# A change to a kernel

A Trainium2 kernel in raw Bass. Each change is traced through the code before it is run; then its result is given, and at the end why.

## The inputs

From the reference program:

~~~python
D_MODEL = 1024
BATCH = 1
SEQ = 256
DEPTH = 2
GRID_W = 64
CTX_LEN = 256
EPS = 1e-6
ROPE_BASE = 10000.0
ATTN_BLOCK = 128
A_HEADS = 4
A_DK = 128
A_DV = 128
A_WIDTH = A_HEADS * A_DK
HGRN_CHUNK = 16
B_HEADS = 4
B_HALF = 64
B_DV = 2 * B_HALF
B_WIDTH = B_HEADS * B_DV
EVEN_IN = 5 * A_WIDTH + 3 * B_WIDTH
C_HEADS = 16
C_KV_HEADS = 4
C_HEAD_DIM = 64
C_WINDOW = 128
ODD_IN = (C_HEADS + 2 * C_KV_HEADS) * C_HEAD_DIM
N_EXPERTS = 16
N_GROUPS = 4
EXPERTS_PER_GROUP = N_EXPERTS // N_GROUPS
TOP_K = 2
D_EXPERT = 1024
MOE_BLOCK = 128
N_EVEN = (DEPTH + 1) // 2
N_ODD = DEPTH // 2
F32 = jnp.float32
DEPTH_2 = 1
F_GROUP_W = 128
F_WIDTH = D_MODEL // 2
F_GROUPS = F_WIDTH // F_GROUP_W
D_INNER = (3 * D_MODEL) // 2
SSD_HEAD_DIM = 64
SSD_HEADS = D_INNER // SSD_HEAD_DIM
SSD_GROUPS = 4
D_STATE = 128
CONV_W = 3
CHUNK = 128
CONV_CH = D_INNER + 2 * SSD_GROUPS * D_STATE
N_BRANCH = 2
P_IN = F_WIDTH + D_INNER + CONV_CH + 2 * SSD_HEADS + N_BRANCH * D_MODEL
EC_FACTOR = 2
def setup_inputs(seed=0):
    out = dict(first_inputs(seed))
    for name, value in second_inputs(seed + 1).items():
        if name != "x":
            out[name + "_2"] = value
    return out
def setup_inputs(seed=0):
    import zlib
    import numpy as np
    out = dict(_drawn_inputs(seed))
    spreads = {}
    factors = {'hgrn_lb_logits': 3.872,
     'hgrn_onorm_g': 3.215,
     'swa_sink': 8.0,
     'norm_ffn_post_2': 4.029,
     'd_skip_2': 2.953}
    for name, (base, spread) in spreads.items():
        noise = np.random.default_rng([zlib.crc32(name.encode()), seed]).standard_normal(out[name].shape)
        drawn = base * np.exp(spread * noise) if base else spread * noise
        out[name] = __import__('jax').numpy.asarray(drawn.astype(out[name].dtype))
    for name, factor in factors.items():
        out[name] = (out[name] * factor).astype(out[name].dtype)
    return out
~~~

## The kernel

This version passes the check below. Parts that the changes do not touch are left out, as marked.

~~~python
import math
import numpy as np
import concourse.bass as bass
from concourse import mybir
P = 128
D = 1024
NS = 5
SLOT = 8 * 512
F32 = mybir.dt.float32
U32 = mybir.dt.uint32
I32 = mybir.dt.int32
F32R = mybir.dt.float32r
# ... lines 13 to 18 left out
C_ID, C_LE, C_LT, C_GE, C_COS, C_SIN, C_ROT, C_NF, C_NB = 0, 128, 256, 384, 512, 768, 1024, 1152, 1280
# ... lines 20 to 76 left out
        self.sem, self.base, self.step = sem, base, step
# ... lines 78 to 82 left out
    def new(self, name, by, step=1):
# ... lines 84 to 92 left out
    def retire(self, total, *sigs):
        for s in sigs:
            self.idle[s.by].append((s.sem, s.base + s.step * total))
class Steps:
    def __init__(self, eng, sem):
        self.eng, self.sem, self.n = eng, sem, 0
# ... lines 99 to 107 left out
class Pieces:
# ... lines 109 to 111 left out
    def add(self, key, src, by, k=8, width=512):
# ... lines 113 to 116 left out
    def place(self, slots, start, end, extra=(), once=(), first=0, going=None):
# ... lines 118 to 122 left out
        for n in range(start, end):
# ... lines 124 to 135 left out
def program(nc, I, out):
    pe, dve, act, pool, sp = nc.tensor, nc.vector, nc.scalar, nc.gpsimd, nc.sync
    S = Signals(nc)
# ... lines 139 to 164 left out
    KC = fixed("KC", C_KEEP + 7)[:, 0:C_KEEP]
# ... lines 166 to 176 left out
    ident = KC[:, C_ID:C_ID + P]
# ... lines 178 to 199 left out
    def mm(o, l, r, start, stop, **kw):
        return pe.matmul(o, l, r, start=start, stop=stop, **kw)
# ... lines 202 to 277 left out
        s, (_, _, k, width) = W.slot[n], W.rows[n]
# ... lines 279 to 307 left out
    def sync_pieces(start, end):
        for n in range(start, end):
# ... lines 310 to 313 left out
            elif before is not None:
# ... lines 315 to 318 left out
    class Cut:
# ... lines 320 to 329 left out
        def scalar(self, i):
# ... lines 331 to 336 left out
            act.copy(self.bufs[i % len(self.bufs)][0], w).then_inc(self.high.sem, 1)
        def vector(self, i):
# ... lines 339 to 343 left out
            dve.tensor_tensor(low, w, high.bitcast(F32), ALU.subtract).then_inc(self.low.sem, 1)
# ... lines 345 to 356 left out
        def tensor(self, i, outs, parts, q, first, last):
            h, l = (two(a) for a in self.bufs[i % len(self.bufs)])
            pe.wait_ge(*self.low(self.first + i))
            for o, (th, tl) in zip(outs, parts):
                for c in range(2):
# ... lines 362 to 364 left out
                    end = mm(o, tl(2 * q + c), h[:, c, :], False, e_)
            end.then_inc(self.done.sem, 1)
        def tensor_row(self, i, outs, parts, k):
# ... lines 368 to 373 left out
            for j, o in enumerate(outs):
                end = mm(o, xl, h[:, j, :], False, k == 7)
            end.then_inc(self.done.sem, 1)
# ... lines 377 to 380 left out
    def normed(chunks, shift, scale, U, HT, rs, squares, there=(), mod_there=()):
# ... lines 382 to 390 left out
        def of_bank(t):
            r = groups[t // 4]
            for j in range(2):
                k = 2 * (t % 4) + j
                yield (HT[:, k, 256 * r:256 * r + 256], bank(t)[:, 256 * j:256 * j + 256],
                       MT[:, k, scale + r:scale + r + 1], MT[:, k, shift + r:shift + r + 1])
        class stage:
# ... lines 398 to 444 left out
            def tensor_mod():
                for s in mod_there:
                    pe.wait_ge(*s)
                for k in range(8):
                    last = pe.transpose(bank(7)[:, 12 * k:12 * k + 12], MOD[:, k * P:(k + 1) * P], ident[0:12, 0:12])
                last.then_inc(mod_turned.sem, 1)
            def tensor_turn(banks):
                for t in banks:
# ... lines 453 to 458 left out
                    for j in range(2):
                        k = 2 * (t % 4) + j
                        for c in range(2):
                            last = pe.transpose(bank(t)[:, 256 * j + c * P:256 * j + (c + 1) * P],
                                                U[:, 2 * r + c, k * P:(k + 1) * P], ident)
# ... lines 464 to 480 left out
    def to_all(src, n):
        return to_row(src).to_broadcast([P, n])
    h4 = lambda a: a.rearrange("p (h t) -> p h t", h=4)
# ... lines 484 to 508 left out
        _, _, bias, gains, _, _, h = MODS[u]
        _, GB, br = mod_tiles(u)
# ... lines 511 to 522 left out
    def mod_tensor(u):
        tag, half, _, _, _, js, h = MODS[u]
        sums, _, br = mod_tiles(u)
        groups, whole = mod_banks(u)
        for j in js:
# ... lines 528 to 536 left out
            yield
# ... lines 538 to 546 left out
        yield
    def mod_vector(u):
        tag, _, _, _, dst, js, h = MODS[u]
        sums, GB, _ = mod_tiles(u)
        for _ in js:
            yield
# ... lines 553 to 558 left out
        yield
    def mod_scalar(u):
        _, _, _, _, dst, js, h = MODS[u]
        _, GB, _ = mod_tiles(u)
        for _ in js:
            yield
        act.wait_ge(*mod_done(u))
        act.dma_start(dst[:, 512 * h:512 * h + 512], GB).then_inc(mod_out.sem, 16)
        yield
    def all_of(g):
        for _ in g:
# ... lines 570 to 590 left out
    def front_tensor():
        pe.wait_ge(*c_in(3))
        pe.wait_ge(*consts_in(0))
        pe.transpose(bank(7)[:, 0:32], c_rows, ident[0:32, 0:32]).then_inc(c_turned.sem, 1)
# ... lines 595 to 661 left out
    def part_scalar(HT, HP, q):
        sl = slice(2 * q, 2 * q + 2)
        act.copy(HP[0][:, sl, :], HT[:, sl, :]).then_inc(part_high.sem, 1)
    def part_vector(HT, HP, q):
        sl = slice(2 * q, 2 * q + 2)
        dve.wait_ge(*part_high(q))
        dve.tensor_tensor(HP[1][:, sl, :], HT[:, sl, :], HP[0][:, sl, :].bitcast(F32), ALU.subtract).then_inc(part_low.sem, 1)
    def project_a_scalar():
# ... lines 670 to 677 left out
        for n in range(3):
# ... lines 679 to 687 left out
            if n == 0:
                act.wait_ge(*lb_taken(1))
                act.activation(lg, lg, ACT.Exp).then_inc(lb_exped.sem, 1)
# ... lines 691 to 694 left out
    def project_a_vector():
# ... lines 696 to 721 left out
        for n in range(3):
# ... lines 723 to 726 left out
            if n == 0:
                vs.settle(dve.tensor_tensor(t8, lg[:, 0:8], lg[:, 8:16], ALU.max))
                vs.settle(dve.tensor_tensor(t8, t8, lg[:, 16:24], ALU.max))
                dve.tensor_tensor(l3, l3, t8.unsqueeze(1).to_broadcast([P, 3, 8]), ALU.subtract).then_inc(lb_taken.sem, 1)
# ... lines 731 to 746 left out
    def project_a_tensor():
# ... lines 748 to 750 left out
        pe.transpose(bank(7)[:, 0:24], lbr[0:24, :], ident[0:24, 0:24]).then_inc(lb_turned.sem, 1)
# ... lines 752 to 769 left out
        meet(eng)
    S.retire(1, ht_out, lb_turned, q_taken, lb_made, lb_exped)
    S.retire(2, f_taken, lb_taken, forgotten, logged, chain_set)
    S.retire(4, v_taken, part_high, part_low)
    O = chunked(room("O", 2048, 9984), 4)
    hgrn_tiles = [[room("hgrn", 512, 13568 + 4096 * d + 512 * i) for i in range(8)] for d in range(2)]
    near_blocks = [room("near_blocks", P, 21760 + P * d) for d in range(2)]
    small_top[0] = keep_small
    ets = [small(4), small(4)]
    cleared = S.new("cleared", "pool")
    recur = []
    for d in range(2):
        recur.append({n: S.new(f"{n}_{d}", by) for by, names in (
            ("dve", ("diff", "weighed", "gathered", "grown", "o_taken", "left", "keyed", "s_taken")),
            ("act", ("end_exp", "exped", "grow_exp", "left_exp", "t_taken", "placed", "assembled")),
            ("pe", ("scored", "o_made", "t_made", "s_made"))) for n in names})
    def chunk_order(d):
        return ((2, 3, 0, 1), (3, 2, 1, 0))[d]
    def hgrn_bank(d, k):
        return bank(3 * d + k % 3)
    def halves(d):
        return (1, 0) if d == 0 else (0, 1)
    def level_bank(d, step, l):
# ... lines 793 to 833 stand in the diff
                    mask4 = lv[:, o_:o_ + 32].unsqueeze(1).to_broadcast([P, 4, 32])
                    b = level_bank(d, step, l)[:, 0:P]
                    dve.wait_ge(*R["scored"](8 * step + l))
                    if l == 2:
                        dve.wait_ge(*lv_in(0))
                        if step:
                            dve.wait_ge(*R["assembled"](step - 1))
                        ins = dve.tensor_tensor(h4(near_), h4(b), mask4, ALU.mult)
                    else:
# ... lines 843 to 883 stand in the diff
        def place_far(step):
            b = h4(level_bank(d, step, 0))
            act.wait_ge(*R["scored"](8 * step + 1))
            if step:
                act.wait_ge(*R["o_made"](step - 1))
            else:
                act.wait_ge(*cleared(d))
            for at, n in ((0, 64), (0, 32), (64, 32)):
                s_, t_ = slice(at + n * ks, at + n * ks + n), slice(at + n * qs, at + n * qs + n)
# ... lines 893 to 917 stand in the diff
                ins = act.copy(h4(A_)[sl, :, sl], h4(near_blocks[d])[sl, :, :])
            ins.then_inc(R["assembled"].sem, 1)
# ... lines 920 to 939 stand in the diff
                    l = i - 1
                    if l > 4:
                        pe.wait_ge(*R["gathered"](6 * step + l - 5))
# ... lines 943 to 952 stand in the diff
                    if l < 2:
                        n = 64 >> l
                        for at in range(0, P, 2 * n):
                            s_, t_ = slice(at + n * ks, at + n * ks + n), slice(at + n * qs, at + n * qs + n)
                            for h in range(4):
                                last = mm(h4(b)[s_, h, t_], h4(kl)[:, h, s_], h4(ql)[:, h, t_], True, True)
                    else:
                        for h in range(4):
                            for j in range(4):
                                sl = slice(32 * j, 32 * j + 32)
# ... lines 963 to 986 stand in the diff
                last = mm(b[:, h, :], h4(tA)[:, h, :], V[:, c, h * P:(h + 1) * P], True, True)
            last.then_inc(R["s_made"].sem, 1)
            yield
    def mods(one, us, turns=1):
        for u in us:
            for _ in one(u):
                for _ in range(turns):
                    yield
    def hgrn_gpsimd():
        after_meeting(pool, 1)
        for d in range(2):
            pool.memset(hgrn_tiles[d][5], 0.0).then_inc(cleared.sem, 1)
        for u in range(2, 6):
            mod_gpsimd(u)
    hgrn_gpsimd()
    in_turns(hgrn_tensor(0), hgrn_tensor(1), mods(mod_tensor, range(2, 6), turns=2))
    in_turns(hgrn_vector(0), hgrn_vector(1), mods(mod_vector, range(2, 6), turns=2))
    in_turns(hgrn_scalar(0), hgrn_scalar(1), mods(mod_scalar, range(2, 6), turns=2))
    for eng in (pe, act, dve):
# ... lines 1006 to 1017 stand in the diff
    small_top[0] = keep_small
    ss = small(16)
    ht_in, mod_back = S.new("ht_in", "act_q", 16), S.new("mod_back", "pool_q", 16)
    x_back = S.new("x_back", "act_q", 16)
    sq_summed, sq_rooted = S.new("o_squared", "dve"), S.new("o_rooted", "act")
    def onorm_scalar():
        act.dma_start(HT.rearrange("p c t -> p (c t)"), HD).then_inc(ht_in.sem, 16)
        act.dma_start(X[:, 0:2, :], I["x"][0].rearrange("(c p) d -> p c d", p=P)).then_inc(x_back.sem, 16)
        act.dma_start(X[:, 2:4, :], I["ctx"][0].rearrange("(c p) d -> p c d", p=P)).then_inc(x_back.sem, 16)
        act.wait_ge(*mod_out(3))
        ready_table(ACT.Sqrt)
        act.wait_ge(*sq_summed(0))
        act.activation(ss, ss, ACT.Sqrt).then_inc(sq_rooted.sem, 1)
    def onorm_vector():
        squares = hgrn_tiles[1]
        for c in allc:
            vs.add(dve.tensor_tensor(squares[c], O[:, c, :], O[:, c, :], ALU.mult))
        dve.wait_ge(*vs.now)
        for c in allc:
            vs.add(dve.tensor_reduce(ss[:, 4 * c:4 * c + 4], h4(squares[c]), AX.X, ALU.add))
        dve.wait_ge(*vs.now)
        dve.tensor_scalar(ss, ss, 1.0 / 128, EPS, ALU.mult, ALU.add).then_inc(sq_summed.sem, 1)
        dve.wait_ge(*sq_rooted(0))
        vs.settle(dve.reciprocal(ss, ss))
        dve.wait_ge(*on_in(0))
        for c in allc:
            for h in range(4):
                sl = slice(h * P, (h + 1) * P)
                dve.scalar_tensor_tensor(out=G[:, c, sl], in0=O[:, c, sl], scalar=ss[:, 4 * c + h:4 * c + h + 1], in1=on,
# ... lines 1047 to 1060 left out
    hm = h4
# ... lines 1062 to 1067 left out
    lam4, sub, lt, l2, lam = small(256), small(128), small(128), small(2), small(1)
# ... lines 1069 to 1076 left out
    def project_b_gpsimd():
# ... lines 1078 to 1082 left out
        for dst, n in [(XP, n) for n in range(NZ)] + [(YP, n) for n in range(16, NZ)]:
            pool.dma_start(dst[n * P:(n + 1) * P, :].rearrange("p (a b) -> p a b", a=4),
                           zeros.unsqueeze(1).to_broadcast([P, 4, 256])).then_inc(xp_zero.sem, 16)
    def project_b_scalar():
        for q in range(4):
            act.copy(HP2[0][:, 2 * q:2 * q + 2, :], HT[:, 2 * q:2 * q + 2, :]).then_inc(part_high.sem, 1)
# ... lines 1089 to 1091 left out
        for n in range(4):
            for q in range(4):
                cutB.scalar(4 * n + q + 2)
            if n == 0:
# ... lines 1096 to 1101 left out
                act.activation(l2, l2, ACT.Exp).then_inc(lam_exped.sem, 1)
        act.wait_ge(*cutB.through(15))
        for c in (1, 3):
            act.copy(VA[:, c, :], bank(4 + c))
    def project_b_vector():
# ... lines 1107 to 1117 left out
        for n in range(4):
            for q in range(4):
                cutB.vector(4 * n + q + 2)
            if n == 0:
# ... lines 1122 to 1125 left out
                for j in range(2):
                    vs.add(dve.tensor_tensor(lt[:, j * 64:j * 64 + 64], lam4[:, 128 * j:128 * j + 64],
                                             lam4[:, 128 * j + 64:128 * j + 128], ALU.mult))
                dve.wait_ge(*vs.now)
                dve.tensor_reduce(l2, two(lt), AX.X, ALU.add).then_inc(lam_summed.sem, 1)
                dve.wait_ge(*lam_exped(0))
                vs.settle(dve.tensor_tensor(lam, l2[:, 1:2], l2[:, 0:1], ALU.subtract))
                vs.add(dve.tensor_scalar(lam, lam, 0.8 - 0.6 * math.exp(-0.0), None, ALU.subtract))
            elif n < 3:
# ... lines 1135 to 1146 left out
    def part_vector2(q):
        sl = slice(2 * q, 2 * q + 2)
        dve.wait_ge(*part_high(q))
        dve.tensor_tensor(HP2[1][:, sl, :], HT[:, sl, :], HP2[0][:, sl, :].bitcast(F32), ALU.subtract).then_inc(part_low.sem, 1)
# ... lines 1151 to 1194 left out
    def staggered_turns(n, *stages):
        for i in range(n + len(stages) - 1):
# ... lines 1197 to 1199 left out
            yield
    def staggered(n, *stages):
        all_of(staggered_turns(n, *stages))
    def diff_tensor():
# ... lines 1204 to 1212 left out
        def turn(u):
# ... lines 1214 to 1218 left out
            for j in range(nk // P):
                last = pe.transpose(b[:, j * P:(j + 1) * P], Pm[0][u % 4][:, j * P:(j + 1) * P], ident)
# ... lines 1221 to 1232 left out
    def diff_scalar():
        def exps(u):
            nk, st = keys_of(u // 4)[1], sts[u % 4]
            act.wait_ge(*maxed(u))
            for m in range(2):
                ins = act.activation(Pm[m][u % 4][:, 0:nk], bank(2 * (u % 2) + m)[:, 0:nk], ACT.Exp,
                                     bias=st[:, m:m + 1], scale=0.125, accum_out=st[:, 2 + m:3 + m])
            ins.then_inc(exped.sem, 1)
        def take(u):
            nk = keys_of(u // 4)[1]
            if u % 2:
# ... lines 1244 to 1246 left out
                act.copy(aT[1][:, 0:nk], bank(5)[:, 0:nk]).then_inc(odd_taken.sem, 1)
# ... lines 1248 to 1251 left out
    def diff_vector():
# ... lines 1253 to 1274 left out
        def keep(u):
            if u % 4 == 3:
                dve.wait_ge(*valued(u))
                first = inv[:, 2 * u - 6:2 * u + 2].rearrange("p (h m) -> p h m", m=2)[:, :, 0:1]
                dve.tensor_tensor(h4(YB[:, u // 4, :]), h4(bank(6 + u // 4 % 2)), first.to_broadcast([P, 4, P]),
# ... lines 1280 to 1286 left out
        for c in allc:
            vs.add(dve.tensor_reduce(ss[:, 4 * c:4 * c + 4], h4(Pm[0][c]), AX.X, ALU.add))
# ... lines 1289 to 1315 left out
    def wo_tensor():
        for t in range(8):
            c, src = t // 2, (G, YC)[t % 2]
            for i in range(4):
                last = pe.transpose(bank(t)[:, i * P:(i + 1) * P], src[:, c, i * P:(i + 1) * P], ident)
            last.then_inc(y_turned.sem, 1)
        pe.wait_ge(*mod_back(0))
        for r in range(2):
            pe.wait_ge(*y_low(5 + 2 * r))
            for h in range(2):
                last = mm(bank(4 + 2 * r + h), ident[0:12, 4 + r:5 + r].to_broadcast([12, P]),
# ... lines 1327 to 1333 left out
    def wo_scalar():
        for t in range(8):
            c, j = t // 2, 4 * (t % 2)
            act.wait_ge(*y_turned(t))
            act.copy(YP_[0][:, j:j + 4, c * P:(c + 1) * P], chunked(bank(t), 4)).then_inc(y_high.sem, 1)
# ... lines 1339 to 1345 left out
    def wo_vector():
        for t in range(8):
# ... lines 1348 to 1350 left out
            dve.tensor_tensor(YP_[1][:, j:j + 4, sl], chunked(bank(t), 4), YP_[0][:, j:j + 4, sl].bitcast(F32),
                              ALU.subtract).then_inc(y_low.sem, 1)
# ... lines 1353 to 1382 left out
    def routed(layer, chunks, BL, zeroed, resume):
# ... lines 1384 to 1424 left out
        def route_tensor():
# ... lines 1426 to 1432 left out
            for t in range(2 * nch):
# ... lines 1434 to 1438 left out
                for j in range(4):
                    last = pe.transpose(bank(2 + t % 6)[:, j * P:(j + 1) * P], HT[:, 4 * g + j, c * P:(c + 1) * P], ident)
# ... lines 1441 to 1454 left out
        def route_scalar():
            def rows(ts):
                for t in ts:
                    c, g = divmod(t, 2)
                    act.wait_ge(*row_turned(t))
                    act.copy(H[:, c, 512 * g:512 * g + 512], bank(2 + t % 6)).then_inc(row_made.sem, 1)
# ... lines 1461 to 1464 left out
        def first_of_max(dst, val, weights, view, k):
            vs.settle(dve.tensor_reduce(red, view(val), AX.X, ALU.max))
            vs.settle(dve.tensor_tensor(view(dst), view(val), red.unsqueeze(2).to_broadcast([P, nch, k]), ALU.is_equal))
            vs.settle(dve.tensor_tensor(view(dst), view(dst), weights.unsqueeze(1).to_broadcast([P, nch, k]), ALU.mult))
            vs.settle(dve.tensor_reduce(red, view(dst), AX.X, ALU.max))
            vs.settle(dve.tensor_tensor(view(dst), view(dst), red.unsqueeze(2).to_broadcast([P, nch, k]), ALU.is_equal))
        def route_vector():
# ... lines 1472 to 1479 left out
            vs.settle(dve.tensor_tensor(v3(sel), v3(aff), rb.unsqueeze(1).to_broadcast([P, nch, 16]), ALU.add))
# ... lines 1481 to 1490 left out
            vs.settle(dve.tensor_scalar(gt, gt, 1.0, 2 * BIG, ALU.subtract, ALU.mult))
            vs.settle(dve.tensor_tensor(g4(t1), g4(sel), gt.unsqueeze(2).to_broadcast([P, Gn, 4]), ALU.add))
# ... lines 1493 to 1510 left out
            vs.settle(dve.tensor_tensor(exc, inc, exc, ALU.subtract))
# ... lines 1512 to 1514 left out
            e3 = KC[:, C_EX:C_EX + 16].unsqueeze(1).to_broadcast([P, nch, 16])
            vs.settle(dve.tensor_tensor(v3(tt), v3(blk), e3, ALU.subtract))
            vs.settle(dve.tensor_tensor(v3(t1), v3(tt), exc.unsqueeze(1).to_broadcast([P, nch, 16]), ALU.add))
# ... lines 1518 to 1520 left out
            vs.settle(dve.tensor_tensor(t1, t1, tt, ALU.subtract))
# ... lines 1522 to 1560 left out
        class Blocks:
            def __init__(self, more):
# ... lines 1563 to 1581 left out
                elif wide:
# ... lines 1583 to 1605 left out
        def wide_turn_tensor(B, t, src):
            if t > 1:
                pe.wait_ge(*B.low(t - 2))
            for i in range(4):
                last = pe.transpose(bank(6 + t % 2)[:, i * P:(i + 1) * P], src[:, i * P:(i + 1) * P], ident)
            last.then_inc(B.turned.sem, 1)
        def wide_turn_scalar(B, t, dst, j):
            act.wait_ge(*B.turned(t))
            act.copy(dst[0][:, j:j + 4, :], chunked(bank(6 + t % 2), 4)).then_inc(B.high.sem, 1)
        def wide_turn_vector(B, t, dst, j):
            dve.wait_ge(*B.high(t))
            dve.tensor_tensor(dst[1][:, j:j + 4, :], chunked(bank(6 + t % 2), 4), dst[0][:, j:j + 4, :].bitcast(F32),
                              ALU.subtract).then_inc(B.low.sem, 1)
# ... lines 1619 to 1647 left out
        def wide_cuts_scalar(B, m, mt, ks=range(8), end=24 * 16):
            for k in ks:
                if B.first_unit(m, mt) + k + 4 < end:
                    B.cut.scalar(B.first_unit(m, mt) + k + 4)
        def wide_cuts_vector(B, m, mt, ks=range(8), end=24 * 16):
            for k in ks:
                if B.first_unit(m, mt) + k + 4 < end:
# ... lines 1655 to 1665 left out
        def wide_out_scalar(B, m):
# ... lines 1667 to 1669 left out
            act.copy(yo[m % 2][:, 512:1024], bank(5)).then_inc(B.y[1].sem, 1)
# ... lines 1671 to 1745 left out
        def wide_one_scalar(B, m):
# ... lines 1747 to 1753 left out
            wide_cuts_scalar(B, m, "d", end=24 * m + 24)
            wide_out_scalar(B, m)
        def wide_one_vector(B, m):
# ... lines 1757 to 1763 left out
            wide_cuts_vector(B, m, "d", end=24 * m + 24)
            wide_out_vector(B, m)
        def narrow_in_tensor(B, m):
# ... lines 1767 to 1769 left out
            for i in range(8):
                last = pe.transpose(bank(4)[:, i * 64:(i + 1) * 64], xe[m % 2][0:64, i * P:(i + 1) * P], ident[0:64, 0:64])
            last.then_inc(B.x_turned.sem, 1)
        def narrow_in_scalar(B, m):
            act.wait_ge(*B.x_turned(m))
            act.copy(xeT[m % 2], chunked(bank(4), 8)).then_inc(B.x_taken.sem, 1)
# ... lines 1776 to 1784 left out
        def narrow_tensor(B, m):
# ... lines 1786 to 1798 left out
            for j in range(4):
                last = pe.transpose(bank(5)[:, j * P:(j + 1) * P], hid[i][:, j * P:(j + 1) * P], ident)
# ... lines 1801 to 1870 left out
        def more_sync(m):
# ... lines 1872 to 1875 left out
            for k, (mt, h) in enumerate(order):
                if k >= NS:
                    sp.wait_ge(*B2.let_go(m, k - NS))
                elif m:
# ... lines 1880 to 1927 left out
        R = [room("row", D, D * i) for i in range(2 * nch)]
# ... lines 1929 to 1948 left out
        def combine_tensor():
            for r in groups:
                for h in range(2):
                    last = mm(bank(2 * r + h), ident[0:12, 10 + r:11 + r].to_broadcast([12, P]),
# ... lines 1953 to 1984 left out
    mod_there, _, _ = routed(0, allc, P, xp_zero(2 * NZ - 17), (end0, moe1 + NS))
# ... lines 1986 to 2015 left out
    def qkv_tensor():
# ... lines 2017 to 2029 left out
        for u in range(14):
# ... lines 2031 to 2036 left out
            for c in range(8):
                if u < 8:
                    last = mm(b[:, 0:256], w[:, c, u % 4 * P:(u % 4 + 1) * P], HT[:, c, 0:256], c == 0, c == 7)
                elif u < 10:
# ... lines 2041 to 2049 left out
    def qkv_scalar():
        for u in range(14):
# ... lines 2052 to 2054 left out
            else:
                act.copy(qkv_dst(u), bank(u % 4)[:, 0:512 if u < 10 else 256]).then_inc(raw.sem, 1)
    def qkv_vector():
        dve.tensor_tensor(twice, ident[:, 0:64].unsqueeze(1).to_broadcast([P, 2, 64]),
                          ident[:, 64:P].unsqueeze(1).to_broadcast([P, 2, 64]), ALU.add).then_inc(twice_made.sem, 1)
# ... lines 2060 to 2093 left out
    def window_tensor():
# ... lines 2095 to 2101 left out
        def turn(p):
            qi, h, g, us = pair_of(p)
            for i, u in enumerate(us):
# ... lines 2105 to 2107 left out
                for j in range(4):
                    last = pe.transpose(bank(4 + i)[:, j * P:(j + 1) * P], Sx[u % 4][:, j * P:(j + 1) * P], ident)
# ... lines 2110 to 2123 left out
    def window_scalar():
        def exps(p):
            qi, h, g, us = pair_of(p)
            act.wait_ge(*biased(p))
            for i, u in enumerate(us):
# ... lines 2129 to 2131 left out
                act.activation(Sx[u % 4], bank(u % 4), ACT.Exp, bias=st[:, i:i + 1], accum_out=st[:, 2 + i:3 + i])
                act.activation(st[:, 4 + i:5 + i], sink[:, h + i:h + i + 1], ACT.Exp, bias=st[:, i:i + 1]).then_inc(exped.sem, 1)
        def take(p):
            qi, h, g, us = pair_of(p)
            for i, u in enumerate(us):
                if u % 4 < 3:
# ... lines 2138 to 2140 left out
                    act.copy(aT[g % 2][:, u % 4 * 512:u % 4 * 512 + 512], bank(4 + i)).then_inc(odd_taken.sem, 1)
        def keep(p):
            qi, h, g, us = pair_of(p)
            if p % 2:
                act.wait_ge(*valued(g))
                act.copy(YT1[:, h // 2 - 1:h // 2 + 1, qi * P:(qi + 1) * P], two(value_bank(g))).then_inc(y_taken.sem, 1)
# ... lines 2147 to 2198 left out
    def owo_tensor():
        for h in range(2):
            last = mm(bank(6 + h), ident[0:12, 4:5].to_broadcast([12, P]), MOD[:, h * 512:h * 512 + 512], True, True)
# ... lines 2202 to 2320 left out
    def conv_tensor():
# ... lines 2322 to 2342 left out
        def turn(i):
            ch = chunk_at(i)
            if ch < 16:
# ... lines 2346 to 2348 left out
                for c in allc:
                    last = pe.transpose(bank(4 + ch % 2)[:, c * P:(c + 1) * P], conv_dst(ch)[:, c * P:(c + 1) * P], ident)
# ... lines 2351 to 2361 left out
        pe.transpose(bank(6)[:, 0:80], cwr[0:80, :], ident[0:80, 0:80]).then_inc(cw_turned.sem, 1)
# ... lines 2363 to 2369 left out
    def conv_scalar():
# ... lines 2371 to 2385 left out
        def take(i):
            ch = chunk_at(i)
            if ch < 16 and ch % 2:
                act.wait_ge(*conv_turned(ch))
                act.copy(turn_dst(ch), chunked(bank(5), 4)).then_inc(odd_taken.sem, 1)
        def sums(ch):
            if ch == 0:
                act.wait_ge(*sums_taken(0))
                act.activation(LD, LD, ACT.Ln)
                act.activation(ET, bank(6)[:, 192:384], ACT.Exp)
                act.activation(WS, WS, ACT.Exp)
                act.activation(EA, AC, ACT.Exp).then_inc(sums_exped.sem, 1)
# ... lines 2398 to 2403 left out
        acts.settle(act.activation(U, U, ACT.Exp))
        act.activation(U, U, ACT.Ln, bias=1.0)
        act.activation(alog, alog, ACT.Exp).then_inc(dt_exped.sem, 1)
        act.wait_ge(*cw_taken(0))
        staggered(20, scale, silu, take, sums)
    def conv_vector():
# ... lines 2410 to 2432 left out
        def sums(ch):
            if ch == 0:
                dve.wait_ge(*sums_made(0))
                vs.settle(dve.tensor_copy(AC, bank(6)[:, 0:192]))
                dve.tensor_tensor(WS, bank(6)[:, 192:384], AC, ALU.subtract).then_inc(sums_taken.sem, 1)
                dve.wait_ge(*sums_exped(0))
                dve.tensor_tensor(WS, WS, DT, ALU.mult)
                vs.settle(dve.tensor_tensor(NA, LD, AC, ALU.subtract))
# ... lines 2441 to 2447 left out
        vs.settle(dve.tensor_tensor(v4(DT), v4(bank(7)[:, 0:192]), dtb.unsqueeze(1).to_broadcast([P, 4, 48]), ALU.add))
# ... lines 2449 to 2455 left out
        dve.tensor_tensor(v4(DA), v4(DT), alog.unsqueeze(1).to_broadcast([P, 4, 48]), ALU.mult).then_inc(dt_made.sem, 1)
# ... lines 2457 to 2474 left out
    def by_head(a, c, d, g):
        return a[:, c * 48 + d * 24 + 6 * g:c * 48 + d * 24 + 6 * g + 6].unsqueeze(2).to_broadcast([P, 6, 64])
# ... lines 2477 to 2498 left out
    def states_scalar():
        act.copy(unit_mask, ident)
        act.copy(far_mask, KC[:, C_NF:C_NF + 2 * P])
        for k, (_, d, c, _) in enumerate(STATES[0:2]):
            act.wait_ge(*op_made(k))
            for g in range(4):
                ins = act.copy(HS[d][:, g * 384:(g + 1) * 384], bank(4 * k, 4)[:, g * 512:g * 512 + 384])
# ... lines 2506 to 2513 left out
    def states_vector():
        def weigh(n):
# ... lines 2516 to 2518 left out
            dve.tensor_tensor(heads(XWs[n % 2]), heads(XH[:, c, :]),
                              WS[:, c * 48 + d * 24:c * 48 + d * 24 + 24].unsqueeze(2).to_broadcast([P, 24, 64]),
# ... lines 2521 to 2563 left out
    weighed, y_made, y_added = S.new("weighed", "dve"), S.new("y_made", "pe"), S.new("y_added", "dve")
    def within_tensor(c):
        def decays(u):
# ... lines 2567 to 2569 left out
            mm(two(bank(v % 3)), unit_mask, far_mask.unsqueeze(1).to_broadcast([P, 2, 2 * P]), True, False)
            for hh in range(2):
                for d in range(2):
                    o = bank(v % 3)[:, (hh * 2 + d) * P:(hh * 2 + d + 1) * P]
                    col = c * 48 + d * 24 + 2 * u + hh
                    last = mm(o, DA[:, col:col + 1].to_broadcast([P, P]), KC[:, (C_LE, C_GE)[d]:(C_LE, C_GE)[d] + P], False, hh + d == 2)
            last.then_inc(decay_made.sem, 1)
        def products(u):
# ... lines 2578 to 2580 left out
            pe.wait_ge(*weighed(v))
# ... lines 2582 to 2592 left out
    def within_scalar(c):
        for u in range(12):
            v = 12 * c + u
            act.wait_ge(*decay_made(v))
            if v > 2:
                act.wait_ge(*weighed(v - 3))
# ... lines 2599 to 2604 left out
    def within_vector(c):
        def weigh(u):
# ... lines 2607 to 2613 left out
            dve.tensor_tensor(two(ww), two(ww), CB[:, u // 3 * P:(u // 3 + 1) * P].unsqueeze(1).to_broadcast([P, 2, P]),
                              ALU.mult).then_inc(weighed.sem, 1)
# ... lines 2616 to 2623 left out
        if c:
            dve.wait_ge(*weighed(11))
# ... lines 2626 to 2670 left out
    s_taken = S.new("ssd_taken", "dve"), S.new("ssd_taken", "act")
# ... lines 2672 to 2699 left out
    def mix_tensor():
# ... lines 2701 to 2757 left out
        for c in xc:
            pe.wait_ge(*s_taken[c](0))
# ... lines 2760 to 2769 left out
        for c in xc:
            pe.wait_ge(*s_taken[c](1))
# ... lines 2772 to 2790 left out
    def mix_scalar():
# ... lines 2792 to 2794 left out
        def high_y(ts):
            for t in ts:
                act.wait_ge(*y_turned(t))
                act.copy(y_dst(t, 0), chunked(bank(t), 4)).then_inc(y_high.sem, 1)
        def high_merged(g):
            for t in (2 * g, 2 * g + 1):
                act.wait_ge(*m_turned(t))
                act.copy(m_dst(t, 0), chunked(m_bank(t), 4)).then_inc(m_high.sem, 1)
# ... lines 2803 to 2821 left out
        act.copy(UF[:, 1, :], bank(7)).then_inc(uf_taken[1].sem, 1)
        high_y(range(3, 6))
        cuts((18,))
        for g in (1, 3):
            act.wait_ge(*v_made(g))
            act.copy(V1[:, g, :], v_bank(g)).then_inc(v_taken[1].sem, 1)
        cuts(range(19, 25))
        act.wait_ge(*cutM.through(21))
        act.copy(SB[:, 1, 0:512], bank(3)).then_inc(s_taken[1].sem, 1)
        for g in (1, 3):
            act.wait_ge(*ft_made(g))
            act.copy(FT[:, g, :], v_bank(g)[:, 0:256]).then_inc(ft_taken[1].sem, 1)
        cuts(range(25, 28))
        act.wait_ge(*cutM.through(27))
        act.copy(SB[:, 1, 512:1024], bank(5)).then_inc(s_taken[1].sem, 1)
        cuts(range(28, 31))
        for h in range(2):
            act.wait_ge(*four_there(h, 1))
            act.copy(FBR[:, 1, 512 * h:512 * h + 512], four_bank(h, 1)).then_inc(four_taken[1].sem, 1)
# ... lines 2841 to 2854 left out
        for h in range(2):
            act.wait_ge(*cutM.through(47 + 4 * h))
            act.copy(SB[:, 1, h * 512:h * 512 + 512], bank(OUT_BANKS[h] + 1)).then_inc(out_taken[1].sem, 1)
# ... lines 2858 to 2869 left out
    def mix_vector():
# ... lines 2871 to 2873 left out
        def low_y(ts):
            for t in ts:
                dve.wait_ge(*y_high(t))
                dve.tensor_tensor(y_dst(t, 1), chunked(bank(t), 4), y_dst(t, 0).bitcast(F32), ALU.subtract).then_inc(y_low.sem, 1)
        def low_merged(g):
            for t in (2 * g, 2 * g + 1):
                dve.wait_ge(*m_high(t))
                dve.tensor_tensor(m_dst(t, 1), chunked(m_bank(t), 4), m_dst(t, 0).bitcast(F32), ALU.subtract).then_inc(m_low.sem, 1)
# ... lines 2882 to 2910 left out
        dve.tensor_copy(SB[:, 0, 0:512], bank(2)).then_inc(s_taken[0].sem, 1)
# ... lines 2912 to 2916 left out
        dve.tensor_copy(SB[:, 0, 512:1024], bank(4)).then_inc(s_taken[0].sem, 1)
# ... lines 2918 to 2921 left out
        for c in xc:
            dve.wait_ge(*s_taken[c](1))
# ... lines 2924 to 3039 left out
    def choice_scalar():
        ready_table(ACT.Exp)
        act.wait_ge(*shifted(0))
        act.activation(af, af, ACT.Exp).then_inc(af_exped.sem, 1)
        for t in range(4):
            c, g = divmod(t, 2)
            act.wait_ge(*row_turned(t))
            act.copy(H[:, c, 512 * g:512 * g + 512], bank((1, 2, 3, 7)[t])).then_inc(row_made.sem, 1)
        for k in (1, 3, 5, 7):
            act.wait_ge(*xe_made(k))
            act.copy(XE[:, k, :], bank(k)).then_inc(odd_taken.sem, 1)
        act.wait_ge(*sw_turned(1))
        act.copy(SWT[:, :, P:2 * P], chunked(bank(1), 4)).then_inc(odd_taken.sem, 1)
    def choice_vector():
# ... lines 3054 to 3060 left out
        dve.tensor_tensor(a3, a3, rm.unsqueeze(2).to_broadcast([P, 2, 16]), ALU.subtract).then_inc(shifted.sem, 1)
# ... lines 3062 to 3064 left out
        dve.tensor_tensor(a3, a3, rm.unsqueeze(2).to_broadcast([P, 2, 16]), ALU.mult).then_inc(af_made.sem, 1)
# ... lines 3066 to 3075 left out
        dve.tensor_scalar(pz, pz, 1.0, None, ALU.subtract).then_inc(placed_.sem, 1)
# ... lines 3077 to 3152 left out
    def experts_scalar():
        for g in range(4):
# ... lines 3155 to 3157 left out
            for h in range(2):
                act.wait_ge(*consumed(W.at[2, 4 * g + 3, "d", 1]))
                act.copy(YE[:, g, h * 512:h * 512 + 512], bank(4 + h)).then_inc(ye_taken.sem, 1)
# ... lines 3161 to 3207 left out
    arrays, ins = {}, {}
# ... lines 3209 to 3211 left out
        ins[name] = nc.dram_tensor(f"in_{name}", a.shape, F32, kind="ExternalInput").ap()
# ... lines 3213 to 3216 left out
~~~

## The check

Each version is built for the chip and then run in the instruction-level simulator with its race detector on. The run must end, and the outputs must be finite and agree with the reference within bounds. A version can fail by a data race, a semaphore race, a deadlock, NaN or inf, wrong values, a read of memory that it has not written, or a refusal by the build. The simulator fills memory that was never written with NaN and refuses most reads of bytes that still belong to an earlier tile.

## Change 1, to the kernel above

~~~diff
--- before.py
+++ after.py
@@ -793,41 +793,73 @@
         return hgrn_bank(d, 10 * step + max(l - 1, 0))
     def level_view(a, l):
         return a.rearrange("p (n s b) -> p n s b", s=2, b=64 >> l)
-    def level_tiles(d, c):
+    def level_tiles(d, step, l):
         e2, _, ee, kk, qq, _, _, _ = hgrn_tiles[d]
-        return (ee, e2), (qq, kk)
+        return ((ee, qq), (e2, kk))[(7 * step + l) % 2]
     def keys_and_sums(d, c):
         return (FF, FB)[d][:, c, :, :].rearrange("p h t -> p (h t)"), CU[d][:, 512 * c:512 * c + 512]
     def hgrn_vector(d):
-        _, _, ee, kk, qq, A_, tA, Sf = hgrn_tiles[d]
+        _, lt, _, _, _, A_, tA, Sf = hgrn_tiles[d]
         near_ = near_blocks[d]
         S_, et, R = h4(Sf), ets[d], recur[d]
         end = 127 if d == 0 else 0
         qs, ks = halves(d)
+        def take_output(step):
+            c = chunk_order(d)[step]
+            b = hgrn_bank(d, 10 * step + 8)
+            dve.wait_ge(*R["o_made"](step))
+            if step % 2 == 0:
+                ins = dve.tensor_copy(O[:, c, :], b)
+            else:
+                dve.wait_ge(*recur[1 - d]["o_taken"](step - 1))
+                ins = dve.tensor_tensor(O[:, c, :], O[:, c, :], b, ALU.add)
+            ins.then_inc(R["o_taken"].sem, 1)
+        def take_state(step):
+            b = hgrn_bank(d, 10 * step + 9)
+            dve.wait_ge(*R["s_made"](step))
+            if step == 0:
+                ins = dve.tensor_copy(Sf, b)
+            else:
+                dve.wait_ge(*R["end_exp"](step))
+                for h in range(4):
+                    ins = dve.scalar_tensor_tensor(out=S_[:, h, :], in0=S_[:, h, :], scalar=et[:, h:h + 1],
+                                                   in1=h4(b)[:, h, :], op0=ALU.mult, op1=ALU.add)
+            ins.then_inc(R["s_taken"].sem, 1)
         for step, c in enumerate(chunk_order(d)):
             Qf = Q[:, c, :, :].rearrange("p h t -> p (h t)")
             kt_, cum = keys_and_sums(d, c)
-            es, ws = level_tiles(d, c)
             yield
             for i in range(10):
+                if step and i == 2:
+                    take_output(step - 1)
+                if step and i == 3:
+                    take_state(step - 1)
                 if i < 7:
                     l = i
                     hb = 64 >> l
                     r_ = level_view(cum, l)[:, :, ks, hb - 1 if d == 0 else 0].unsqueeze(2).to_broadcast([P, 256 // hb, 2 * hb])
                     n2 = lambda a: a.rearrange("p (n b) -> p n b", b=2 * hb)
-                    if l > 1:
+                    if 7 * step + l > 1:
                         dve.wait_ge(*R["weighed"](7 * step + l - 2))
-                    dve.tensor_tensor(n2(es[l % 2]), n2(cum), r_, ALU.subtract).then_inc(R["diff"].sem, 1)
+                    if step > 1 and l == 1:
+                        dve.wait_ge(*R["grown"](step - 2))
+                    e, _ = level_tiles(d, step, l)
+                    dve.tensor_tensor(n2(e), n2(cum), r_, ALU.subtract).then_inc(R["diff"].sem, 1)
                 if 1 <= i < 8:
                     l = i - 1
-                    e, w = es[l % 2], ws[l % 2]
+                    e, w = level_tiles(d, step, l)
                     dve.wait_ge(*R["exped"](7 * step + l))
                     if l > 1:
                         dve.wait_ge(*R["scored"](8 * step + l - 2))
+                    elif step and l == 1:
+                        dve.wait_ge(*R["o_made"](step - 1))
                     for s, of in ((qs, Qf), (ks, kt_)):
                         ins = dve.tensor_tensor(level_view(w, l)[:, :, s, :], level_view(of, l)[:, :, s, :],
                                                 level_view(e, l)[:, :, s, :], ALU.mult)
                     ins.then_inc(R["weighed"].sem, 1)
+                if i == 9 and step < 3:
+                    dve.wait_ge(*R["left_exp"](step))
+                    dve.tensor_tensor(lt, kt_, lt, ALU.mult).then_inc(R["keyed"].sem, 1)
                 if 4 <= i:
                     l = i - 2
                     o_ = (5 * d + l - 2) * 32 if l < 7 else 320
@@ -843,41 +875,21 @@
                         dve.wait_ge(*R["gathered"](6 * step + l - 3))
                         ins = dve.copy_predicated(h4(near_), mask4.bitcast(U32), h4(b))
                     ins.then_inc(R["gathered"].sem, 1)
+                if i == 7 and step < 3:
+                    dve.tensor_tensor(h4(lt), h4(cum)[:, :, end:end + 1].to_broadcast([P, 4, P]), h4(cum),
+                                      ALU.subtract).then_inc(R["left"].sem, 1)
                 yield
             if step:
+                e, w = level_tiles(d, step, 6)
                 dve.wait_ge(*R["grow_exp"](step - 1))
                 dve.wait_ge(*R["scored"](8 * step + 7))
-                dve.tensor_tensor(qq, Qf, ee, ALU.mult).then_inc(R["grown"].sem, 1)
-            yield
-            b = hgrn_bank(d, 10 * step + 7)
-            dve.wait_ge(*R["o_made"](step))
-            if step % 2 == 0:
-                ins = dve.tensor_copy(O[:, c, :], b)
-            else:
-                dve.wait_ge(*recur[1 - d]["o_taken"](step - 1))
-                ins = dve.tensor_tensor(O[:, c, :], O[:, c, :], b, ALU.add)
-            ins.then_inc(R["o_taken"].sem, 1)
-            if step == 3:
-                return
-            dve.wait_ge(*R["o_taken"](step))
-            dve.tensor_tensor(h4(ee), h4(cum)[:, :, end:end + 1].to_broadcast([P, 4, P]), h4(cum),
-                              ALU.subtract).then_inc(R["left"].sem, 1)
-            dve.wait_ge(*R["left_exp"](step))
-            dve.tensor_tensor(kk, kt_, ee, ALU.mult).then_inc(R["keyed"].sem, 1)
+                dve.tensor_tensor(w, Qf, e, ALU.mult).then_inc(R["grown"].sem, 1)
             yield
             yield
-            b = hgrn_bank(d, 10 * step + 9)
-            dve.wait_ge(*R["s_made"](step))
-            if step == 0:
-                ins = dve.tensor_copy(Sf, b)
-            else:
-                dve.wait_ge(*R["end_exp"](step))
-                for h in range(4):
-                    ins = dve.scalar_tensor_tensor(out=S_[:, h, :], in0=S_[:, h, :], scalar=et[:, h:h + 1],
-                                                   in1=h4(b)[:, h, :], op0=ALU.mult, op1=ALU.add)
-            ins.then_inc(R["s_taken"].sem, 1)
+            yield
+        take_output(3)
     def hgrn_scalar(d):
-        _, _, ee, kk, qq, A_, tA, Sf = hgrn_tiles[d]
+        _, lt, _, _, _, A_, tA, Sf = hgrn_tiles[d]
         et, R = ets[d], recur[d]
         end = 127 if d == 0 else 0
         qs, ks = halves(d)
@@ -893,25 +905,28 @@
                 ins = act.copy(h4(A_)[s_, :, t_], b[s_, :, t_])
             ins.then_inc(R["placed"].sem, 1)
         for step, c in enumerate(chunk_order(d)):
-            es, _ = level_tiles(d, c)
             _, cum = keys_and_sums(d, c)
             yield
-            if step:
-                act.wait_ge(*R["s_taken"](step - 1))
-            act.activation(et, h4(cum)[:, :, end], ACT.Exp).then_inc(R["end_exp"].sem, 1)
             for i in range(10):
                 if i < 7:
                     act.wait_ge(*R["diff"](7 * step + i))
-                    ev = level_view(es[i % 2], i)
+                    ev = level_view(level_tiles(d, step, i)[0], i)
                     for s, sign in zip(halves(d), (1.0, -1.0)):
                         ins = act.activation(ev[:, :, s, :], ev[:, :, s, :], ACT.Exp, scale=sign)
                     ins.then_inc(R["exped"].sem, 1)
                 if i == 3:
                     place_far(step)
+                if i == 6 and step < 3:
+                    if step:
+                        act.wait_ge(*R["s_taken"](step - 1))
+                    act.activation(et, h4(cum)[:, :, end], ACT.Exp).then_inc(R["end_exp"].sem, 1)
+                if i == 7 and step:
+                    act.wait_ge(*R["weighed"](7 * step + 6))
+                    act.activation(level_tiles(d, step, 6)[0], cum, ACT.Exp).then_inc(R["grow_exp"].sem, 1)
+                if i == 8 and step < 3:
+                    act.wait_ge(*R["left"](step))
+                    act.activation(lt, lt, ACT.Exp).then_inc(R["left_exp"].sem, 1)
                 yield
-            if step:
-                act.wait_ge(*R["weighed"](7 * step + 6))
-                act.activation(ee, cum, ACT.Exp).then_inc(R["grow_exp"].sem, 1)
             act.wait_ge(*R["gathered"](6 * step + 5))
             for i in range(4):
                 sl = slice(32 * i, 32 * i + 32)
@@ -920,20 +935,17 @@
             yield
             if step == 3:
                 return
-            act.wait_ge(*R["left"](step))
-            act.activation(ee, ee, ACT.Exp).then_inc(R["left_exp"].sem, 1)
             yield
             act.wait_ge(*R["t_made"](step))
-            act.copy(tA, hgrn_bank(d, 10 * step + 8)).then_inc(R["t_taken"].sem, 1)
+            act.copy(tA, hgrn_bank(d, 10 * step + 7)).then_inc(R["t_taken"].sem, 1)
             yield
     def hgrn_tensor(d):
-        _, _, ee, kk, qq, A_, tA, Sf = hgrn_tiles[d]
+        _, lt, _, _, _, A_, tA, Sf = hgrn_tiles[d]
         S_, R = h4(Sf), recur[d]
         qs, ks = halves(d)
         for step, c in enumerate(chunk_order(d)):
             Qf = Q[:, c, :, :].rearrange("p h t -> p (h t)")
             kt_, _ = keys_and_sums(d, c)
-            _, ws = level_tiles(d, c)
             yield
             for i in range(10):
                 if 1 <= i < 9:
@@ -943,10 +955,10 @@
                     elif l == 4:
                         pe.wait_ge(*R["placed"](step))
                     elif step and l != 1:
-                        pe.wait_ge(*R[("o_taken", "", "t_taken", "s_taken")[l]](step - 1))
+                        pe.wait_ge(*R[("t_taken", "", "o_taken", "s_taken")[l]](step - 1))
                     if l < 7:
                         pe.wait_ge(*R["weighed"](7 * step + l))
-                        kl, ql = ws[l % 2], ws[l % 2]
+                        kl = ql = level_tiles(d, step, l)[1]
                     else:
                         kl, ql = kt_, Qf
                     b = level_bank(d, step, l)
@@ -963,24 +975,26 @@
                                 last = mm(b[sl, 32 * h:32 * h + 32], h4(kl)[:, h, sl], h4(ql)[:, h, sl], True, True)
                     last.then_inc(R["scored"].sem, 1)
                 yield
-            b = h4(hgrn_bank(d, 10 * step + 7))
+            if step < 3:
+                b = h4(hgrn_bank(d, 10 * step + 7))
+                pe.wait_ge(*R["gathered"](6 * step + 3))
+                pe.wait_ge(*R["keyed"](step))
+                for h in range(4):
+                    last = pe.transpose(b[:, h, :], h4(lt)[:, h, :], ident)
+                last.then_inc(R["t_made"].sem, 1)
+                yield
+            b = h4(hgrn_bank(d, 10 * step + 8))
             pe.wait_ge(*R["assembled"](step))
             if step:
                 pe.wait_ge(*R["grown"](step - 1))
             for h in range(4):
                 last = mm(b[:, h, :], h4(A_)[:, h, :], V[:, c, h * P:(h + 1) * P], True, step == 0)
                 if step:
-                    last = mm(b[:, h, :], h4(qq)[:, h, :], S_[:, h, :], False, True)
+                    last = mm(b[:, h, :], h4(level_tiles(d, step, 6)[1])[:, h, :], S_[:, h, :], False, True)
             last.then_inc(R["o_made"].sem, 1)
             yield
             if step == 3:
                 return
-            b = h4(hgrn_bank(d, 10 * step + 8))
-            pe.wait_ge(*R["keyed"](step))
-            for h in range(4):
-                last = pe.transpose(b[:, h, :], h4(kk)[:, h, :], ident)
-            last.then_inc(R["t_made"].sem, 1)
-            yield
             b = h4(hgrn_bank(d, 10 * step + 9))
             pe.wait_ge(*R["t_taken"](step))
             for h in range(4):
@@ -1006,12 +1020,12 @@
         meet(eng)
     for d in range(2):
         R = recur[d]
-        S.retire(4, R["o_taken"], R["end_exp"], R["o_made"])
+        S.retire(4, R["o_taken"], R["o_made"])
         S.retire(28, R["diff"], R["weighed"], R["exped"])
         S.retire(24, R["gathered"])
         S.retire(32, R["scored"])
         S.retire(4, R["placed"], R["assembled"])
-        S.retire(3, R["grown"], R["left"], R["keyed"], R["s_taken"], R["grow_exp"], R["left_exp"], R["t_taken"],
+        S.retire(3, R["end_exp"], R["grown"], R["left"], R["keyed"], R["s_taken"], R["grow_exp"], R["left_exp"], R["t_taken"],
                  R["t_made"], R["s_made"])
     G = chunked(room("G", 2048, 0), 4)
     HT = chunked(room("HT", 8 * 512, 2048), 8)
~~~

### Trace

1. Hunks in order.
 - `level_tiles(d, step, l)` picks (ee, qq) or (e2, kk) by parity of 7·step+l.
 - `hgrn_vector`: `take_output` and `take_state` move to i=2 and i=3 of the next step; diff gains waits across steps; `left` (i=7) and `keyed` (i=9) use `lt` = `hgrn_tiles[d][1]`.
 - `hgrn_scalar`: `end_exp` moves to i=6 and skips step 3, `grow_exp` to i=7, `left_exp` to i=8; `tA` comes from bank index 7.
 - `hgrn_tensor`: transpose at index 7 comes before output at index 8; level waits become t_taken, o_taken, s_taken.
 - Retire: `end_exp` 4 becomes 3.

2. PSUM rotation. `hgrn_bank` gives `bank(3 * d + k % 3)`, so index k reuses the bank of k−3. For step 1, d=0: levels 0 and 1 use k=10 (bank 1), last held by k=7, the transpose, read by act under t_taken(0). PE waits exactly `t_taken` at l=0. Level 2 is k=11, previous k=8, the output: `o_taken`. Level 3 is k=12, previous k=9: `s_taken`. Level 4 (k=13) follows k=10: `placed`. Levels 5 to 7 follow levels 2 to 4: `gathered(6 * step + l - 5)`. Transpose k=17 follows k=14, level 5, and waits `gathered(6 * step + 3)`. Output k=18 follows level 6; `assembled` itself waits gathered 5. State k=19 follows level 7, covered by that same `assembled`. Every bank is drained before its rewrite, so no collision of the kind the Trainium skill's PSUM page describes.

3. e tiles. Step 0 has u=0..6, step 1 has 7..13, step 2 has 14..20. Diff u waits weighed(u−2): u=7 waits weighed(5), u=8 waits weighed(6). Does a grow factor get overwritten? `grow_exp` in step 1 writes the u=13 tile (odd, e2) after weighed(13). Its next diff writer is u=15, step 2, l=1, which waits `grown(step - 2)` = grown(0), the step 1 product. For step 1, l=1 no grown exists, and the guard `step > 1` matches. In step 3, u=22 shares u=20's tile and waits grown(1). Closed.

4. w tiles. Weighed u=7 (kk) was last read at u=5 by PE, scored index 5; the step 0 gather already waited scored(7). Weighed u=8 (qq) shares u=6; the branch `elif step and l == 1` waits o_made(0). In step 2, u=15 (kk) shares u=13, which `grown` overwrote for the output product; o_made(1) orders that read. For l=2, u=9 shares u=7 and waits scored(8). `grown` writes only after scored(8·step+7), so level 6 has been read. PE reads it as `level_tiles(d, step, 6)[1]`, the tile DVE wrote.

5. `lt`. Who writes it first? DVE `left` fills all 512 columns, act waits `left`, DVE `keyed` waits `left_exp`, PE waits `keyed`. Is the next `left` safe at step 1, i=7? `take_state(0)` at i=3 waited s_made(0), issued after the transposes; the skill states that MATMULs complete in program order, and the state matmul also depends on t_taken, hence on t_made. Closed. `lt` is within the eight rooms already allocated (13568+512 for d=0). Left-out `mod_tiles` does not show whether anyone else borrows it; no printed line does.

6. `et` and `Sf`. `end_exp(1)` is issued at step 1, i=6 after s_taken(0). `take_state(1)` at step 2, i=3 waits end_exp(1) and s_made(1). The rewrite at step 2, i=6 waits s_taken(1). Step 3 takes state 2 with end_exp(2) and needs no fourth exponential. `Sf` is rewritten after s_made(step−1), which follows the output matmul reading it; the new output reads it after PE's s_taken wait at l=3. Ordered through PE in both directions.

7. `tA` and `A_`. Act copies k=7 into `tA` after t_made(step); PE's previous state matmul precedes those transposes. `place_far` still waits o_made(step−1), so the old A_ is no longer read. `near_` still waits assembled(step−1).

8. O. At step 1, d=0 adds into chunk 3, which d=1 copied at step 0: wait on other o_taken(0). At step 3, d=0 adds into chunk 1, copied by d=1 at step 2: other o_taken(2), issued at step 3, i=2. The final `take_output(3)` stands after both. All four chunks are still written once and added once.

9. Deadlock. Turns per step, steps 0 to 2: vector 1+10+3, scalar 1+10+3, tensor 1+10+3, so 14 each. Let turn g=i+1 in the loop. Vector left g=8, scalar left_exp g=9, vector keyed g=10, tensor transpose g=11, output g=12, scalar t_taken g=13, tensor state g=13. Grow_exp g=8 waits weighed 6 at vector g=8; grown is g=11. Next step: o_taken g=3 before PE l=2 at g=4; s_taken g=4 before PE l=3 at g=5 and before act i=6 at g=7. Place_far g=4 waits scored 1 at g=3. Each wait looks to an earlier turn or to an acyclic pair in the same turn.

10. Is a cycle hidden in weighed l=1 waiting o_made(step−1)? PE issues that output before any level of the new step, needing assembled (g=11) and grown (g=11), both earlier. At step 3 the transpose is skipped and output falls at g=11 beside grown, whose own waits lie at g=8 and g=9. No cycle. Mod generators keep their turns and touch none of these signals in printed lines.

11. Counts at retirement. end_exp steps 0..2 = 3; left, keyed, left_exp, t_taken, t_made, s_made, s_taken = 3; grow_exp and grown steps 1..3 = 3; o_taken = 3 moved plus 1 final = 4; o_made 4; diff, weighed, exped 28; scored 32; gathered 24. These match the constants, so the later reuse of idle semaphores starts from the right base.

12. Own-engine hazards. The removed DVE wait on o_taken(step) guarded nothing that the new `left` touches: it writes lt, reads cum. `grown` reads e only after act's grow_exp. The final O write precedes `meet`, as the old final write did; the lines of `meet` are left out. Operands are the same forms as before: DVE and act on SBUF, transpose from SBUF to PSUM.

13. Weighing: the riskiest new accesses are the alternating tiles' reuse across a step, closed by `dve.wait_ge(*R["grown"](step - 2))` and `dve.wait_ge(*R["o_made"](step - 1))`, and the unused tile `lt`, closed by the s_made wait in `take_state`. No fault was found; the remaining doubt is the left-out helpers. The forecast is that the version passes.

Verdict before the run: it passes the check (chance of passing: 88 in 100).

### Result

The version passed the check. It also gave the right result on a Trainium2 chip.

## Why change 1 passed

A near version deadlocked:

~~~text
DeadlockException: Deadlock detected!
simulate(): machine quiescent with 11 timeline(s) still parked — deadlock:
  Core 0: DVE waits for PE, PE waits for DVE.
  The program has branches, so an instruction said to be still to come may never run.
  Core 0: DVE is stuck at I-2837 (EventSemaphore, just before kernel.py:876): turned_29 (Sem145) is 27 and must be >= 28. PE I-1959 (Matmult, kernel.py:201) would add 1, but comes 17 instructions after I-1941, where PE is stuck; 55 more instructions would add to it.
[cut]
~~~

From that version to this one:

~~~diff
--- before.py
+++ after.py
@@ -887,4 +887,5 @@
             yield
             yield
+            yield
         take_output(3)
     def hgrn_scalar(d):
@@ -935,4 +936,5 @@
             if step == 3:
                 return
+            yield
             act.wait_ge(*R["t_made"](step))
             act.copy(tA, hgrn_bank(d, 10 * step + 7)).then_inc(R["t_taken"].sem, 1)
~~~

The weakest place is issue order, because each queue stops at its first unmet wait. `in_turns` interleaves both directions with `mods`, so unequal turns per step in the three `hgrn` generators can close a cycle of waits through the queues. Here steps 0 to 2 take 14 turns on each engine. The printed lines that keep this are the third trailing `yield` before `take_output(3)` in `hgrn_vector` and the `yield` before `act.wait_ge(*R["t_made"](step))`.

The near version lacked those two, so DVE and ScalarE took 13 turns and PE took 14. DVE began steps 1, 2 and 3 at turns 13, 26 and 39, PE at 14, 28 and 42. A gather of level l in step 2 then stood at turn 26+l+3, but its score at 28+l+2, one turn later. In step 3 it was two turns later.

The message shows DVE parked for a PE increment, 27 against 28, just before the `dve.copy_predicated` of the gather. The wait is likely `R["scored"]`, on a reused semaphore. PE was stuck 17 instructions short of the matmul that adds it, likely in the other direction or in `mods` on something DVE issues later. PE's wait is not named.

The reused buffers are ordered by `R["grown"](step - 2)`, `R["o_made"](step - 1)` and PE's `t_taken`, `o_taken` and `s_taken` waits. The rule comes from the code and the message.

The trace in hindsight. The forecast was right. Step 9 decided it: 14 turns on each engine in steps 0 to 2, with every recurrence wait aimed at an earlier turn or an acyclic pair in the same one. It did not say that here equality across engines in steps 0 to 2 is what keeps the interleaving with the other direction and `mods` sound.

Step 12 is false in "DVE and act on SBUF": `take_output` and `take_state` read PSUM banks on DVE, and act copies `hgrn_bank(d, 10 * step + 7)` into `tA`. Those operands remain legal. Step 5 is also inexact in "no printed line does": `onorm_vector` sets `squares = hgrn_tiles[1]` and so writes direction 1's `lt` as `squares[1]`, though only in a later phase, after the recurrence has ended.

Step 10 rested on left-out `mod` lines, and step 5 on a left-out `mod_tiles`. The result settles both doubts for this program: no deadlock, and no race over `lt` in the simulator. The chip run gave the right result separately.

To carry over. When work is moved between turns in generators interleaved by `in_turns`, count the yields per step on every engine, and check that each cross-engine wait still names something issued no later in turn order, with the other direction and `mods` included.
